# A change to a kernel

A Trainium2 kernel in Tile. Each change is traced through the code before it is run; then its result is given, and at the end why.

## The inputs

From the reference program:

~~~python
D_MODEL = 1024
BATCH = 1
SEQ = 512
DEPTH = 1
HEAD_DIM = 64
HEADS_PER_GROUP = 4
ATTN_PAIRS = ((128, 1), (512, 4), (2048, 16))
N_GROUPS = 3
N_ATTN_HEADS = N_GROUPS * HEADS_PER_GROUP
ATTN_WIDTH = N_ATTN_HEADS * HEAD_DIM
ATTN_OUT_WIDTH = HEADS_PER_GROUP * HEAD_DIM
ATTN_BLOCK = 128
ALIBI_MAX_EXP = 8.0
CONF_WIDTH = 768
CONF_KERNEL = 31
SC_WIDTH = 768
SC_KERNEL = 3
N_BRANCHES = 3
D_FF = 2816
FFN_KERNEL = 3
NORM_EPS = 1e-6
IN_WIDTHS = (ATTN_WIDTH, ATTN_WIDTH, ATTN_WIDTH, CONF_WIDTH, CONF_WIDTH, SC_WIDTH, SC_WIDTH, SC_WIDTH, N_BRANCHES * D_MODEL)
IN_WIDTH = 3 * ATTN_WIDTH + 2 * CONF_WIDTH + 3 * SC_WIDTH + N_BRANCHES * D_MODEL
kernel_name = 'hybrid_dilated_attn_conformer_shortconv_block'
_first_inputs = setup_inputs
_narrow_inputs = setup_inputs
~~~

The reference program's inputs, by name, type and shape:

~~~text
x: float32 [1, 512, 1024]
norm1_g: float32 [1, 1024]
w_in: float32 [1, 1024, 9216]
conf_dw_w: float32 [1, 31, 768]
conf_dw_b: float32 [1, 768]
conf_ln_g: float32 [1, 768]
conf_ln_b: float32 [1, 768]
w_conf_out: float32 [1, 768, 1024]
sc_dw_w: float32 [1, 3, 768]
w_sc_out: float32 [1, 768, 1024]
w_attn_out: float32 [1, 256, 1024]
w_o: float32 [1, 1024, 1024]
norm2_g: float32 [1, 1024]
w_up: float32 [1, 1024, 5632]
ffn_dw_w: float32 [1, 3, 5632]
w_down: float32 [1, 2816, 1024]
final_g: float32 [1024]
~~~

## The kernel

This version passes the check below.

~~~python
from collections import deque
from contextlib import ExitStack
import numpy as np
import concourse.bass as bass
import concourse.tile as tile
from concourse import mybir
from concourse._compat import with_exitstack
F32 = mybir.dt.float32
F32R = mybir.dt.float32r
AF = mybir.ActivationFunctionType
ALU = mybir.AluOpType
AX = mybir.AxisListType
P = 128
D = 1024
S = 512
KD = D // P
HEADS = 4
HD = 64
CONF = 768
KC = CONF // P
CONF_K = 31
DFF = 2816
KF = DFF // P
EPS = 1e-6
NEG = -1e30
N_HEADS_ALL = 12
UNIT = 8
N_UNITS = 1280
WARM = 10
GAP = 1
BUSY, FREE = 1.9, 3.0
G1, G2 = 0, 8
CW = 16
CB = CW + KC * CONF_K
LG = CB + KC
LB = LG + KC
SW = LB + KC
FW = SW + KC * 3
NPAR = FW + 2 * KF * 3
BRANCHES = (("w_sc_out", 2, KC), ("w_attn_out", 0, 2), ("w_conf_out", 1, KC))
def weight_units():
    aw = CONF // P
    a0, g0 = 18, 18 + aw
    b0, c0, x0 = 30, 36, 42
    gate0 = 48
    u = []
    for j in range(KC):
        for k in range(KD):
            u += [("w_in", k, a0 + j), ("w_in", k, g0 + j)]
    for g in range(3):
        for m in (0, 6):
            for p in range(2):
                u += [("w_in", k, m + 2 * g + p) for k in range(KD)]
        if g == 0:
            for k in range(KD):
                u += [("w_in", k, 12 + p) for p in range(2)]
    for k in range(KD):
        u += [("w_in", k, 14 + p) for p in range(4)]
    for j in range(KC):
        for m in (c0, x0, b0):
            u += [("w_in", k, m + j) for k in range(KD)]
    for name, br, n in BRANCHES:
        for s in range(KD + 1):
            if s < KD:
                u += [("w_in", k, gate0 + br * KD + s) for k in range(KD)]
            if s >= 1:
                u += [(name, k, s - 1) for k in range(n)]
    for j in range(KD):
        u += [("w_o", k, j) for k in range(KD)]
    for j in range(KF):
        for m in (j, KF + j):
            u += [("w_up", k, m) for k in range(KD)]
    for k in range(KF):
        u += [("w_down", k, c) for c in range(KD)]
    assert len(u) == N_UNITS
    return u
def score_bias():
    slopes = np.exp2(-8.0 * np.arange(1, N_HEADS_ALL + 1, dtype=np.float32) / np.float32(N_HEADS_ALL)).astype(np.float32)
    i = np.arange(P)
    out = np.zeros((4, P, 512), np.float32)
    q, k = i[:, None], np.arange(256)[None, :]
    steps = q + P - k
    ok = (steps >= 0) & (steps <= 128)
    for p in range(2):
        for h in range(2):
            b = np.where(ok, -(slopes[2 * p + h] * steps.astype(np.float32)), np.float32(NEG))
            out[p, :, h * 256 : (h + 1) * 256] = b
    s1 = i[:, None] - i[None, :]
    s2 = s1 // 4
    ok1 = (s1 >= 0) & (s1 <= 128)
    ok2 = (s1 >= 0) & (s2 <= 128) & (s1 % 4 == 0)
    for p in range(2):
        for h in range(2):
            b1 = np.where(ok1, -(slopes[4 + 2 * p + h] * (s1 * 4).astype(np.float32)), np.float32(NEG))
            b2 = np.where(ok2, -(slopes[8 + 2 * p + h] * (s2 * 16).astype(np.float32)), np.float32(NEG))
            out[2 + p, :, h * 256 : h * 256 + 128] = b1
            out[2 + p, :, h * 256 + 128 : (h + 1) * 256] = b2
    return out
def selector():
    s = np.zeros((4, 256), np.float32)
    for h in range(4):
        s[h, (h // 2) * 128 + (h % 2) * 64 : (h // 2) * 128 + (h % 2) * 64 + 64] = 1.0
    return s
@with_exitstack
def trunk(ctx: ExitStack, tc: tile.TileContext, xT, wts, par, bias, sel, ident, fg, out):
    nc = tc.nc
    cp = ctx.enter_context(tc.tile_pool(name="cp", bufs=1))
    wp = ctx.enter_context(tc.tile_pool(name="wp", bufs=3))
    tp = ctx.enter_context(tc.tile_pool(name="tp", bufs=62))
    sp = ctx.enter_context(tc.tile_pool(name="sp", bufs=2))
    pp = ctx.enter_context(tc.tile_pool(name="pp", bufs=8, space=bass.MemoryType.PSUM))
    V, A, T = nc.vector, nc.scalar, nc.tensor
    def t512(dt=F32, name="t", w=512):
        return tp.tile([P, w], dt, tag="t", name=name)
    def ps512(name="ps"):
        return pp.tile([P, 512], F32, tag="ps", name=name)
    chunks = {}
    def prep(c, pieces=1, load=True, work=True):
        n = UNIT * P // pieces
        cut = [slice(i * n, (i + 1) * n) for i in range(pieces)]
        if load:
            w32 = wp.tile([P, UNIT * P], F32, tag="w32", name=f"w32_{c}", bufs=4)
            hi = wp.tile([P, UNIT * P], F32R, tag="whi", name=f"whi_{c}", bufs=WB)
            lo = wp.tile([P, UNIT * P], F32R, tag="wlo", name=f"wlo_{c}", bufs=WB)
            for s in cut:
                nc.sync.dma_start(w32[:, s], wts[c][:, s])
            chunks[c] = (hi, lo)
            w32s[c] = w32
        if work:
            hi, lo = chunks[c]
            for s in cut:
                w_split(c, s)
    w32s = {}
    def w_split(c, s):
        hi, lo = (q[:, s] for q in chunks[c])
        A.copy(hi, w32s[c][:, s])
        V.tensor_tensor(out=lo, in0=w32s[c][:, s], in1=hi.bitcast(F32), op=ALU.subtract)
    WB = 4
    AHEAD = 2
    state = {"unit": 0, "prepped": 0}
    def take(n=1):
        u = state["unit"]
        c, o = divmod(u, UNIT)
        assert o + n <= UNIT
        while state["prepped"] <= min(c + AHEAD, N_UNITS // UNIT - 1):
            prep(state["prepped"])
            state["prepped"] += 1
        state["unit"] += n
        hi, lo = chunks[c]
        return hi[:, o * P : (o + n) * P], lo[:, o * P : (o + n) * P]
    def mm3(ps, w, x, first, last):
        T.matmul(ps, w[0], x[0], start=first, stop=False)
        T.matmul(ps, w[0], x[1], start=False, stop=False)
        T.matmul(ps, w[1], x[0], start=False, stop=last)
    ones32 = cp.tile([P, P], F32, name="ones32")
    V.memset(ones32, 1.0)
    ones = cp.tile([P, P], F32R, name="ones")
    A.copy(ones, ones32)
    zero = t512(F32R, "zero")
    V.memset(zero.bitcast(F32), 0.0)
    warm = ps512("warm")
    for _ in range(WARM):
        T.matmul(warm, zero[:, :P], zero, start=True, stop=True)
    par_sb = cp.tile([P, NPAR], F32, name="par_sb")
    def pc(i):
        return par_sb[:, i : i + 1]
    xts = [t512(name=f"xT{k}") for k in range(KD)]
    def load_x(k, eng=nc.sync):
        eng.dma_start(xts[k], xT[k])
    prep(0, 2, work=False)
    load_x(0, nc.scalar)
    nc.scalar.dma_start(par_sb, par)
    load_x(1)
    load_x(2)
    load_x(3)
    prep(1, 1, work=False)
    for k in range(4, KD):
        load_x(k)
    state["prepped"] = 2
    ident_sb = cp.tile([P, P], F32, name="ident_sb")
    nc.sync.dma_start(ident_sb, ident)
    sel32 = cp.tile([4, 256], F32, name="sel32")
    nc.sync.dma_start(sel32, sel)
    sel_sb = cp.tile([4, 256], F32R, name="sel_sb")
    def split(src, name, hi_scale=None):
        hi = t512(F32R, name + "h")
        lo = t512(F32R, name + "l")
        if hi_scale is None:
            A.copy(hi, src)
            V.tensor_tensor(out=lo, in0=src, in1=hi.bitcast(F32), op=ALU.subtract)
        else:
            A.activation(hi, src, AF.Copy, scale=hi_scale)
            V.scalar_tensor_tensor(out=lo, in0=src, scalar=hi_scale, in1=hi.bitcast(F32), op0=ALU.mult, op1=ALU.subtract)
        return hi, lo
    def tt(out, a, b, op):
        V.tensor_tensor(out=out, in0=a, in1=b, op=op)
    def sumup(parts, name):
        acc = t512(name=name + "acc")
        tt(acc, parts[0], parts[1], ALU.add)
        for q in parts[2:]:
            tt(acc, acc, q, ALU.add)
        return split(acc, name + "s")
    def colsum(hi, lo, name):
        ps = ps512(name + "ps")
        T.matmul(ps, ones, hi, start=True, stop=False)
        T.matmul(ps, ones, lo, start=False, stop=True)
        return ps
    def rsqrt_of(ps, n, name):
        a = t512(name=name + "a")
        V.tensor_scalar(out=a, in0=ps, scalar1=1.0 / n, scalar2=EPS, op0=ALU.mult, op1=ALU.add)
        y = t512(name=name + "y")
        A.activation(y, a, AF.Sqrt)
        r = t512(name=name + "r")
        V.reciprocal(out=r, in_=y)
        A.activation(y, r, AF.Square)
        V.scalar_tensor_tensor(out=y, in0=y, scalar=-0.5, in1=a, op0=ALU.mult, op1=ALU.mult)
        V.scalar_tensor_tensor(out=r, in0=y, scalar=1.5, in1=r, op0=ALU.add, op1=ALU.mult)
        return r
    class Queue:
        def __init__(self):
            self.q = deque()
        def add(self, fn, cost=0.7):
            self.q.append((cost, fn))
        credit = 0.0
        def run(self, budget):
            self.credit += budget
            while self.q and self.credit > 0:
                cost, fn = self.q.popleft()
                fn()
                self.credit -= cost
        def drain(self):
            self.run(1e9)
    due = {}
    now = [0]
    starts = deque()
    def later(n, fn):
        due.setdefault(now[0] + n, []).append(fn)
    def slot():
        now[0] += 1
        for fn in due.pop(now[0], ()):
            fn()
        if starts:
            starts.popleft()()
        conv.run(BUSY if due else FREE)
    xg = []
    for k in range(KD):
        w_split(k // 4, slice(k % 4 * 256, (k % 4 + 1) * 256))
        xg.append(split(xts[k], f"xg{k}", pc(G1 + k)))
    A.copy(sel_sb, sel32)
    box = {}
    def squares():
        sq = []
        for k in range(KD):
            q = t512(name=f"sq{k}")
            A.activation(q, xts[k], AF.Square)
            sq.append(q)
        return sumup(sq, "n1")
    def hn_of(k):
        def fn():
            y = t512(name=f"hy{k}")
            V.scalar_tensor_tensor(out=y, in0=xts[k], scalar=pc(G1 + k), in1=box["r1"], op0=ALU.mult, op1=ALU.mult)
            hn[k] = split(y, f"hn{k}")
        return fn
    hn = [None] * KD
    conv = Queue()
    apad = []
    cacc = [None] * KC
    def conf_in(j):
        pa, pg = ps512(f"pa{j}"), ps512(f"pg{j}")
        for k in range(KD):
            wa, wg = take(), take()
            mm3(pa, wa, xg[k], k == 0, k == KD - 1)
            mm3(pg, wg, xg[k], k == 0, k == KD - 1)
        return pa, pg
    def conf_gate(j, pa, pg):
        r1 = box["r1"]
        g = t512(name=f"cg{j}")
        tt(g, pg, r1, ALU.mult)
        A.activation(g, g, AF.Sigmoid)
        a = t512(name=f"ca{j}", w=512 + CONF_K - 1)
        V.memset(a[:, : CONF_K - 1], 0.0)
        av = a[:, CONF_K - 1 :]
        tt(av, pa, r1, ALU.mult)
        tt(av, av, g, ALU.mult)
        apad.append(a)
    def conv_tasks(j):
        def first():
            cacc[j] = t512(name=f"cc{j}")
            V.tensor_scalar(out=cacc[j], in0=apad[j][:, 0:512], scalar1=pc(CW + j * CONF_K), scalar2=pc(CB + j), op0=ALU.mult, op1=ALU.add)
        def tap(t):
            return lambda: V.scalar_tensor_tensor(
                out=cacc[j], in0=apad[j][:, t : t + 512], scalar=pc(CW + j * CONF_K + t), in1=cacc[j], op0=ALU.mult, op1=ALU.add
            )
        return [first] + [tap(t) for t in range(1, CONF_K)]
    conf = [None] * KC
    def ln_tasks():
        def mean_sum():
            parts = sumup(cacc, "lm")
            later(2, lambda: mean(parts))
        def mean(parts):
            ps = colsum(*parts, "lm")
            box["mu"] = t512(name="mu")
            A.activation(box["mu"], ps, AF.Copy, scale=1.0 / CONF)
            for i in range(3):
                later(1 + i, lambda i=i: centre(i))
        def centre(i):
            for j in (2 * i, 2 * i + 1):
                tt(cacc[j], cacc[j], box["mu"], ALU.subtract)
                q = t512(name=f"lq{j}")
                A.activation(q, cacc[j], AF.Square)
                box[f"lq{j}"] = q
            if i == 2:
                later(1, var_sum)
        def var_sum():
            parts = sumup([box[f"lq{j}"] for j in range(KC)], "lv")
            later(2, lambda: var(parts))
        def var(parts):
            box["lr"] = rsqrt_of(colsum(*parts, "lv"), CONF, "lv")
            for i in range(3):
                later(1 + i, lambda i=i: done(i))
        def done(i):
            for j in (2 * i, 2 * i + 1):
                tt(cacc[j], cacc[j], box["lr"], ALU.mult)
                y = t512(name=f"cy{j}")
                A.activation(y, cacc[j], AF.Silu, scale=pc(LG + j), bias=pc(LB + j))
                conf[j] = split(y, f"cf{j}")
        conv.add(mean_sum, 5)
    def perm(ap):
        return ap.rearrange("p (i c) -> p c i", c=4)
    def qk_tile(name, permuted):
        ps = ps512(name)
        for k in range(KD):
            mm3(ps, take(), hn[k], k == 0, k == KD - 1)
        hi, lo = t512(F32R, name + "h"), t512(F32R, name + "l")
        if permuted:
            v4 = lambda t: t.rearrange("p (c i) -> p c i", c=4)
            A.copy(v4(hi), perm(ps))
            tt(v4(lo), perm(ps), v4(hi.bitcast(F32)), ALU.subtract)
        else:
            A.copy(hi, ps)
            tt(lo, ps, hi.bitcast(F32), ALU.subtract)
        return hi, lo
    vt = {}
    U = {}
    stats = {}
    def v_tiles(s, n):
        w = []
        for k in range(KD):
            w.append(take(n // P))
        for t in range(4):
            ps = ps512(f"pv{s}{t}")
            for k in range(KD):
                if s == 0:
                    xh, xl = (q[:, t * P : (t + 1) * P] for q in hn[k])
                else:
                    xh, xl = (perm(q)[:, t] for q in hn[k])
                wh, wl = w[k]
                T.matmul(ps[:, :n], xh, wh, start=k == 0, stop=False)
                T.matmul(ps[:, :n], xl, wh, start=False, stop=False)
                T.matmul(ps[:, :n], xh, wl, start=False, stop=k == KD - 1)
            hi, lo = t512(F32R, f"v{s}{t}h"), t512(F32R, f"v{s}{t}l")
            A.copy(hi[:, :n], ps[:, :n])
            tt(lo[:, :n], ps[:, :n], hi[:, :n].bitcast(F32), ALU.subtract)
            vt[s, t] = (hi, lo)
            if s or t % 2:
                slot()
    def block(s, t, p, qk, nm, l):
        n = 128 if (s == 0 and t == 0) else 256
        sc = t512(name=f"sc{s}{t}{p}")
        scv = sc[:, : 2 * n].rearrange("p (h k) -> p h k", h=2)
        bv = bias_sb[2 * s + p].rearrange("p (h k) -> p h k", h=2)[:, :, 256 - n :]
        for h in range(2):
            ps = ps512(f"psc{s}{t}{p}{h}")
            rows = slice(h * HD, (h + 1) * HD)
            qs = slice(t * P, (t + 1) * P)
            ks = slice(max(t - 1, 0) * P, (t + 1) * P) if s == 0 else qs
            for i, (q, k) in enumerate(qk):
                o = ps[:, :n] if s == 0 else ps[:, i * P : (i + 1) * P]
                qh, ql = q[p][0][rows, qs], q[p][1][rows, qs]
                kh, kl = k[p][0][rows, ks], k[p][1][rows, ks]
                T.matmul(o, qh, kh, start=True, stop=False)
                T.matmul(o, qh, kl, start=False, stop=False)
                T.matmul(o, ql, kh, start=False, stop=True)
            V.scalar_tensor_tensor(out=scv[:, h], in0=ps[:, :n], scalar=HD**-0.5, in1=bv[:, h], op0=ALU.mult, op1=ALU.add)
        c0 = t * 4 + p * 2
        V.tensor_reduce(out=nm[:, c0 : c0 + 2], in_=scv, op=ALU.max, axis=AX.X, negate=True)
        for h in range(2):
            A.activation(scv[:, h], scv[:, h], AF.Exp, bias=nm[:, c0 + h : c0 + h + 1], accum_out=l[:, c0 + h : c0 + h + 1])
        later(GAP, lambda: block_t(s, t, p, n, sc, scv))
    def block_t(s, t, p, n, sc, scv):
        pt = ps512(f"pt{s}{t}{p}")
        nb = n // P
        for h in range(2):
            for b in range(nb):
                T.transpose(pt[:, (b * 2 + h) * P : (b * 2 + h + 1) * P], scv[:, h, b * P : (b + 1) * P], ident_sb)
        w = nb * 256
        hi, lo = t512(F32R, f"pth{s}{t}{p}"), t512(F32R, f"ptl{s}{t}{p}")
        A.copy(hi[:, :w], pt[:, :w])
        tt(lo[:, :w], pt[:, :w], hi[:, :w].bitcast(F32), ALU.subtract)
        later(1, lambda: block_v(s, t, p, nb, hi, lo))
    def block_v(s, t, p, nb, hi, lo):
        po = ps512(f"po{s}{t}{p}")
        for b in range(nb):
            if s == 0:
                vv, co = vt[0, max(t - 1, 0) + b], p * P
            else:
                vv, co = vt[1, t], b * 256 + p * P
            vh, vl = (q[:, co : co + P] for q in vv)
            bs = slice(b * 256, (b + 1) * 256)
            T.matmul(po[:, :256], vh, hi[:, bs], start=b == 0, stop=False)
            T.matmul(po[:, :256], vh, lo[:, bs], start=False, stop=False)
            T.matmul(po[:, :256], vl, hi[:, bs], start=False, stop=b == nb - 1)
        for h in range(2):
            rows = slice(h * HD, (h + 1) * HD)
            if s == 0:
                A.copy(U[s, p][rows, t * P : (t + 1) * P], po[rows, h * P : (h + 1) * P])
            else:
                A.copy(perm(U[s, p][rows])[:, t], po[rows, h * P : (h + 1) * P])
        if (s, t, p) == (1, 3, 1):
            later(1, combine_rows)
    def attn_tasks(s, qk):
        nm = sp.tile([P, 16], F32, tag=f"nm{s}", name=f"nm{s}")
        l = sp.tile([P, 16], F32, tag=f"l{s}", name=f"l{s}")
        stats[s] = (nm, l)
        for p in range(2):
            U[s, p] = t512(name=f"U{s}{p}")
        for t in range(4):
            for p in range(2):
                starts.append(lambda t=t, p=p: block(s, t, p, qk, nm, l))
    oT = [None, None]
    def combine_rows():
        rows = {}
        for i, nm in enumerate(("m", "l")):
            for s in range(2):
                ps = ps512(f"st{nm}{s}")
                for t in range(4):
                    T.transpose(ps[0:4, t * P : (t + 1) * P], stats[s][i][:, t * 4 : (t + 1) * 4], ident_sb)
                r = t512(name=f"row{nm}{s}")[0:4]
                if s == 0:
                    A.copy(r, ps[0:4])
                else:
                    A.copy(perm(r), ps[0:4].rearrange("p (c i) -> p c i", c=4))
                rows[nm, s] = r
        mn = t512(name="mn")[0:4]
        tt(mn, rows["m", 0], rows["m", 1], ALU.min)
        e = {}
        den = t512(name="den")[0:4]
        for s in range(2):
            d = rows["m", s]
            tt(d, mn, d, ALU.subtract)
            A.activation(d, d, AF.Exp)
            e[s] = d
            tt(rows["l", s], rows["l", s], d, ALU.mult)
        tt(den, rows["l", 0], rows["l", 1], ALU.add)
        V.reciprocal(out=den, in_=den)
        f = {}
        for s in range(2):
            tt(e[s], e[s], den, ALU.mult)
            hi, lo = t512(F32R, f"fh{s}")[0:4], t512(F32R, f"fl{s}")[0:4]
            A.copy(hi, e[s])
            tt(lo, e[s], hi.bitcast(F32), ALU.subtract)
            f[s] = (hi, lo)
        for p in range(2):
            later(3 + p, lambda p=p: combine_out(f, p))
    def combine_out(f, p):
        if True:
            for s in range(2):
                ps = ps512(f"F{s}{p}")
                T.matmul(ps, sel_sb[:, p * P : (p + 1) * P], f[s][0], start=True, stop=False)
                T.matmul(ps, sel_sb[:, p * P : (p + 1) * P], f[s][1], start=False, stop=True)
                tt(U[s, p], ps, U[s, p], ALU.mult)
            tt(U[0, p], U[0, p], U[1, p], ALU.add)
            oT[p] = split(U[0, p], f"oT{p}")
    short = [None] * KC
    def sc_in(j):
        pt = []
        for n in "cxb":
            ps = ps512(f"p{n}{j}")
            for k in range(KD):
                mm3(ps, take(), hn[k], k == 0, k == KD - 1)
            slot()
            pt.append(ps)
            if n == "c":
                c = t512(name=f"sc_c{j}")
                A.copy(c, ps)
            elif n == "x":
                tt(c, ps, c, ALU.mult)
                y = t512(name=f"sc_y{j}")
                A.activation(y, c, AF.Copy, scale=pc(SW + 3 * j + 2))
                for t in (1, 0):
                    d = 2 - t
                    V.scalar_tensor_tensor(
                        out=y[:, d:], in0=c[:, : 512 - d], scalar=pc(SW + 3 * j + t), in1=y[:, d:], op0=ALU.mult, op1=ALU.add
                    )
            else:
                tt(y, ps, y, ALU.mult)
                short[j] = split(y, f"sh{j}")
    got = {}
    for j in range(KC):
        got[j] = conf_in(j)
        if j == 0:
            parts = squares()
            continue
        if j == 1:
            box["r1"] = rsqrt_of(colsum(*parts, "n1"), D, "n1")
        for i in (0, 1) if j == 1 else (j,):
            conf_gate(i, *got[i])
        if j < 5:
            for k in (2 * j - 2, 2 * j - 1):
                hn_of(k)()
        if j % 2 == 1:
            for a, b in zip(conv_tasks(j - 1), conv_tasks(j)):
                conv.add(a)
                conv.add(b)
        conv.run(2.1)
    ln_tasks()
    bias_sb = []
    for i in range(4):
        t = t512(name=f"bias{i}")
        nc.sync.dma_start(t, bias[i])
        bias_sb.append(t)
    def qk_pair(g):
        out = []
        for m in "qk":
            o = []
            for p in range(2):
                o.append(qk_tile(f"{m}{g}{p}", g > 0))
                slot()
            out.append(o)
        return out
    qk0 = qk_pair(0)
    v_tiles(0, 256)
    attn_tasks(0, [qk0])
    qk12 = [qk_pair(1), qk_pair(2)]
    v_tiles(1, 512)
    attn_tasks(1, qk12)
    for j in range(KC):
        sc_in(j)
    mixed = [None] * KD
    def gate(j, br):
        ps = ps512(f"gt{j}{br}")
        for k in range(KD):
            mm3(ps, take(), hn[k], k == 0, k == KD - 1)
        g = t512(name=f"sg{j}{br}")
        A.activation(g, ps, AF.Sigmoid)
        return g
    def merge(j, br, g):
        ps = ps512(f"mo{j}{br}")
        x = {0: oT, 1: conf, 2: short}[br]
        for k in range(len(x)):
            mm3(ps, take(), x[k], k == 0, k == len(x) - 1)
        tt(g, ps, g, ALU.mult)
        if mixed[j] is None:
            mixed[j] = g
        else:
            tt(mixed[j], mixed[j], g, ALU.add)
        if br == BRANCHES[-1][1]:
            mixed[j] = split(mixed[j], f"mx{j}")
    for _, br, n in BRANCHES:
        if br == 0:
            assert oT[1] is not None
        if br == 1:
            assert conf[-1] is not None
        for s in range(KD + 1):
            if s < KD:
                g = gate(s, br)
                slot()
            if s >= 1:
                merge(s - 1, br, before)
                if n > 2:
                    slot()
            before = g
    assert not due
    xr = []
    for k in range(KD):
        t = t512(name=f"xr{k}")
        nc.sync.dma_start(t, xT[k])
        xr.append(t)
    xg2 = []
    sq2 = []
    x1 = []
    for j in range(KD):
        ps = ps512(f"wo{j}")
        for k in range(KD):
            mm3(ps, take(), mixed[k], k == 0, k == KD - 1)
        tt(xr[j], ps, xr[j], ALU.add)
        x1.append(xr[j])
        xg2.append(split(xr[j], f"xh{j}", pc(G2 + j)))
        q = t512(name=f"s2{j}")
        A.activation(q, xr[j], AF.Square)
        sq2.append(q)
        if j == 1:
            acc2 = t512(name="acc2")
            tt(acc2, sq2[0], sq2[1], ALU.add)
        elif j > 1:
            tt(acc2, acc2, q, ALU.add)
    h2 = [None] * KD
    x1t = [[None, None] for _ in range(4)]
    n2s = split(acc2, "n2s")
    def norm2():
        hi, lo = n2s
        ps = ps512("n2ps")
        T.matmul(ps, ones, hi, start=True, stop=False)
        T.matmul(ps, ones, lo, start=False, stop=True)
        box["r2"] = rsqrt_of(ps, D, "n2")
    def h2_of(k):
        y = t512(name=f"h2y{k}")
        V.scalar_tensor_tensor(out=y, in0=x1[k], scalar=pc(G2 + k), in1=box["r2"], op0=ALU.mult, op1=ALU.mult)
        h2[k] = split(y, f"h2{k}")
    def x1_rows(t, hf):
        ps = ps512(f"xt{t}{hf}")
        for i in range(4):
            T.transpose(ps[:, i * P : (i + 1) * P], x1[hf * 4 + i][:, t * P : (t + 1) * P], ident_sb)
        o = t512(name=f"x1t{t}{hf}")
        A.copy(o, ps)
        x1t[t][hf] = o
    RAW = 3
    ff = [None] * KF
    def up_mm(j, m, x):
        ps = ps512(f"up{m}{j}")
        for k in range(KD):
            mm3(ps, take(), x[k], k == 0, k == KD - 1)
        return ps
    def up_conv(j, m, ps, raw):
        w = FW + 3 * (m * KF + j)
        c = t512(name=f"uc{m}{j}")
        if raw:
            u = t512(name=f"uu{m}{j}")
            tt(u, ps, box["r2"], ALU.mult)
            ps = u
        A.activation(c, ps, AF.Copy, scale=pc(w + 2))
        for t in (1, 0):
            d = 2 - t
            V.scalar_tensor_tensor(out=c[:, d:], in0=ps[:, : 512 - d], scalar=pc(w + t), in1=c[:, d:], op0=ALU.mult, op1=ALU.add)
        return c
    KEEP = 3
    def f_split(k, hf):
        hi = t512(F32R, f"fh{k}{hf}")
        s = slice(hf * 256, (hf + 1) * 256)
        A.copy(hi[:, :256], ff[k][:, s])
        lo = hi[:, 256:]
        tt(lo, ff[k][:, s], hi[:, :256].bitcast(F32), ALU.subtract)
        return hi[:, :256], lo
    order = list(range(KF - 1, KF - 1 - KEEP, -1)) + list(range(KF - KEEP))
    use = [(k, 0) for k in range(KF)] + [(k, 1) for k in order]
    parts = {}
    def f_parts(n):
        for i in range(len(parts), min(n + 3, len(use))):
            parts[i] = f_split(*use[i])
        return parts[n]
    for j in range(KF):
        raw = j < RAW
        pss = []
        for m in range(2):
            pss.append(up_mm(j, m, xg2 if raw else h2))
            if j == m == 0:
                norm2()
        cs = [up_conv(j, m, pss[m], raw) for m in range(2)]
        A.activation(cs[0], cs[0], AF.Silu)
        f = t512(name=f"ff{j}")
        tt(f, cs[0], cs[1], ALU.mult)
        ff[j] = f
        if j == KF - 2:
            f_parts(0)
        if j < RAW:
            for k in range(j * KD // RAW, (j + 1) * KD // RAW):
                h2_of(k)
        elif j < RAW + 8:
            x1_rows((j - RAW) // 2, (j - RAW) % 2)
    fg_sb = [t512(name=f"fg{h}") for h in range(2)]
    for h in range(2):
        nc.sync.dma_start(fg_sb[h], fg[:, h * 512 : (h + 1) * 512].broadcast_to([P, 512]))
    base = state["unit"] // UNIT
    state["unit"] = None
    def wd(k):
        c = base + k
        while state["prepped"] <= min(c + AHEAD, N_UNITS // UNIT - 1):
            prep(state["prepped"])
            state["prepped"] += 1
        return chunks[c]
    def down(ps, f, w, t, first, last, pieces, which):
        fh, fl = (q[:, t * P : (t + 1) * P] for q in f)
        for i in which:
            h, a, n = pieces[i]
            wh, wl = (q[:, h * 512 + a : h * 512 + a + n] for q in w)
            o = ps[i][:, :n]
            T.matmul(o, fh, wh, start=first, stop=False)
            T.matmul(o, fl, wh, start=False, stop=False)
            T.matmul(o, fh, wl, start=False, stop=last)
    def rows_of(t, sums):
        a = sp.tile([P, 1], F32, tag="fa", name=f"fa{t}")
        r = sp.tile([P, 1], F32, tag="fr", name=f"fr{t}")
        z = sp.tile([P, 1], F32, tag="fz", name=f"fz{t}")
        tt(a, sums[0], sums[1], ALU.add)
        for q in sums[2:]:
            tt(a, a, q, ALU.add)
        V.tensor_scalar(out=a, in0=a, scalar1=1.0 / D, scalar2=EPS, op0=ALU.mult, op1=ALU.add)
        A.activation(z, a, AF.Sqrt)
        V.reciprocal(out=r, in_=z)
        tt(z, r, r, ALU.mult)
        V.scalar_tensor_tensor(out=z, in0=z, scalar=-0.5, in1=a, op0=ALU.mult, op1=ALU.mult)
        V.scalar_tensor_tensor(out=r, in0=z, scalar=1.5, in1=r, op0=ALU.add, op1=ALU.mult)
        return r
    HALVES = ((0, 0, 512), (1, 0, 512))
    THIRDS = ((0, 0, 512), (1, 0, 256), (1, 256, 256))
    def residual(t, n, ps, piece):
        h, a, w = piece
        q = x1t[t][h][:, a : a + w]
        tt(q, ps[n][:, :w], q, ALU.add)
        ss = sp.tile([P, 1], F32, tag=f"ss{n}", name=f"ss{t}{n}")
        junk = t512(name=f"jk{t}{n}")
        A.activation(junk[:, :w], q, AF.Square, accum_out=ss)
        return ss
    def finish(t, sums, pieces):
        h = pieces[0][0]
        tt(x1t[t][h], x1t[t][h], fg_sb[h], ALU.mult)
        r = rows_of(t, sums)
        for n, (h, a, w) in enumerate(pieces):
            q, g = x1t[t][h][:, a : a + w], fg_sb[h][:, a : a + w]
            if n == 0:
                A.activation(q, q, AF.Copy, scale=r)
            else:
                V.scalar_tensor_tensor(out=q, in0=q, scalar=r, in1=g, op0=ALU.mult, op1=ALU.mult)
            c = h * 512 + a
            nc.sync.dma_start(out[t * P : (t + 1) * P, c : c + w], q)
    acc = [[ps512(f"dn{t}{h}") for h in range(2)] for t in range(2)]
    for k in range(KF):
        f, w = f_parts(k), wd(k)
        for t in range(2):
            down(acc[t], f, w, t, k == 0, k == KF - 1, HALVES, range(2))
    for t in range(2):
        finish(t, [residual(t, n, acc[t], x) for n, x in enumerate(HALVES)], HALVES)
    acc = [[ps512(f"dn{2 + t}{h}") for h in range(2 + t)] for t in range(2)]
    def again(i):
        if i < KF and i not in done:
            done.add(i)
            prep(base + order[i])
    done = set(range(KEEP))
    tail = []
    for i, k in enumerate(order):
        for n in range(i, i + AHEAD + 1):
            again(n)
        f, w = f_parts(KF + i), chunks[base + k]
        if i < KF - KEEP:
            for t in range(2):
                pieces = THIRDS if t else HALVES
                down(acc[t], f, w, t, i == 0, False, pieces, range(len(pieces)))
        else:
            tail.append((f, w))
    for t in range(2):
        sums = []
        pieces = THIRDS if t else HALVES
        for n, x in enumerate(pieces):
            for i, (f, w) in enumerate(tail):
                down(acc[t], f, w, t, False, i == KEEP - 1, pieces, (n,))
            sums.append(residual(2 + t, n, acc[t], x))
        finish(2 + t, sums, pieces)
def pack_weights(a):
    mats = {n: a[n][0] for n in ("w_in", "w_conf_out", "w_sc_out", "w_attn_out", "w_o", "w_up", "w_down")}
    units = weight_units()
    out = np.empty((N_UNITS // UNIT, P, UNIT, P), np.float32)
    for i, (m, k, c) in enumerate(units):
        out[i // UNIT, :, i % UNIT, :] = mats[m][k * P : (k + 1) * P, c * P : (c + 1) * P]
    return out.reshape(N_UNITS // UNIT, P, UNIT * P)
def pack_params(a):
    def rows(v):
        return np.asarray(v).reshape(-1, P).T
    def taps(w):
        k, c = w.shape
        return np.transpose(w.reshape(k, c // P, P), (2, 1, 0)).reshape(P, -1)
    cols = [
        rows(a["norm1_g"][0]),
        rows(a["norm2_g"][0]),
        taps(a["conf_dw_w"][0]),
        rows(a["conf_dw_b"][0]),
        rows(a["conf_ln_g"][0]),
        rows(a["conf_ln_b"][0]),
        taps(a["sc_dw_w"][0]),
        taps(a["ffn_dw_w"][0]),
    ]
    return np.ascontiguousarray(np.concatenate(cols, axis=1))
def kernel(**inputs):
    import concourse.bacc as bacc
    from concourse.bass_utils import run_bass_kernel_spmd
    a = {k: np.asarray(v) for k, v in inputs.items()}
    arrays = {
        "xT": np.ascontiguousarray(a["x"][0].T).reshape(KD, P, S),
        "wts": pack_weights(a),
        "par": pack_params(a),
        "bias": score_bias(),
        "sel": selector(),
        "ident": np.eye(P, dtype=np.float32),
        "fg": np.ascontiguousarray(a["final_g"]).reshape(1, D),
    }
    nc = bacc.Bacc("TRN2", target_bir_lowering=False, num_devices=1)
    args = [nc.dram_tensor(n, v.shape, F32, kind="ExternalInput").ap() for n, v in arrays.items()]
    out = nc.dram_tensor("out", (S, D), F32, kind="ExternalOutput").ap()
    with tile.TileContext(nc) as tc:
        trunk(tc, *args, out)
    r = run_bass_kernel_spmd(nc, [arrays], core_ids=[0])
    return r.results[0]["out"].reshape(1, S, D)
~~~

## The check

Each version is built for the chip and then run in the instruction-level simulator with its race detector on. The run must end, and the outputs must be finite and agree with the reference within bounds. A version can fail by a data race, a semaphore race, a deadlock, NaN or inf, wrong values, a read of memory that it has not written, or a refusal by the build. The simulator fills memory that was never written with NaN and refuses most reads of bytes that still belong to an earlier tile. Tile gives a tile its slot at its first write; tiles of one tag take their slots in the order in which the code first writes them, while other ready work may be reordered; a deadlock over slots is found when the kernel is built.

## Change 1, to the kernel above

~~~diff
--- before.py
+++ after.py
@@ -27,6 +27,7 @@
 UNIT = 8
 N_UNITS = 1280
 WARM = 10
+LATE = 0
 GAP = 1
 BUSY, FREE = 1.9, 3.0
 G1, G2 = 0, 8
@@ -226,7 +227,9 @@
             self.credit += budget
             while self.q and self.credit > 0:
                 cost, fn = self.q.popleft()
+                tc.cur_priority += LATE
                 fn()
+                tc.cur_priority -= LATE
                 self.credit -= cost
         def drain(self):
             self.run(1e9)
@@ -795,7 +798,7 @@
     nc = bacc.Bacc("TRN2", target_bir_lowering=False, num_devices=1)
     args = [nc.dram_tensor(n, v.shape, F32, kind="ExternalInput").ap() for n, v in arrays.items()]
     out = nc.dram_tensor("out", (S, D), F32, kind="ExternalOutput").ap()
-    with tile.TileContext(nc) as tc:
+    with tile.TileContext(nc, linearize=True) as tc:
         trunk(tc, *args, out)
     r = run_bass_kernel_spmd(nc, [arrays], core_ids=[0])
     return r.results[0]["out"].reshape(1, S, D)
~~~

### Trace

1. Hunks, in diff order.
 - `LATE = 0` is a new module constant; no memory is touched.
 - `tc.cur_priority += LATE` and `-= LATE` around `fn()` in `Queue.run` affect the conv tasks (tag `t` tiles and the colsum work they schedule); no shape, tag or index changes.
 - `tile.TileContext(nc, linearize=True)` touches the ordering of every instruction, hence when tags `t`, `ps`, `w32`, `whi`, `wlo` can reuse slots.

2. The priority hunk. Does shifting the priority alter any order? `LATE` is 0, so both additions leave the number as it was, and `fn()` runs exactly as before. `trunk` receives `tc` as an argument, and `Queue.run` is nested inside it, so the name resolves by closure. The attribute itself is not defined in the printed lines; nothing printed contradicts it. This hunk moves no instruction.

3. The `linearize` hunk. By its name, the instructions are laid out in the order in which the code writes them, instead of being picked from ready work. The definition is not printed. Dataflow alone cannot break: each read in code order follows its write (for example `par_sb` is loaded before `split(xts[k], ..., pc(G1 + k))`, and `A.copy(sel_sb, sel32)` follows the DMA). The remaining question is slots: does code order ever first-write a tile while every slot of its tag is held by a tile whose last reader is written later? Other ready work passing the blocked write would rescue that; a linear order would not.

4. Weight slots in ordinary use. `whi` and `wlo` have `bufs=WB`, 4 each. `take` in chunk c calls `prep` through c + `AHEAD` = c + 2. In `conf_in` each take is followed at once by `mm3`. First trips: chunks 0 and 1 are prepared early, and the take of unit 0 prepares 2. On entering chunk 3, `prep(5)` needs a slot, with 3 and 4 held and 2 already read by earlier-written matmuls. Three live chunks fit in four slots. `mm3(ps, take(), ...)` in `qk_tile`, `sc_in`, `gate`, `merge` and `up_mm` has the same form.

5. `v_tiles(0, 256)` takes before it multiplies: `for k in range(KD): w.append(take(n // P))`. Units before it: 6·8·2 = 96 for conf, then 4·8 = 32 for group 0, giving 128, so chunk 16 with offset 0. Sixteen units are chunks 16 and 17. Preparation reaches 17 + 2 = 19. Live chunks 16, 17, 18, 19 number four, which fits exactly.

6. `v_tiles(1, 512)`: 128 + 16 = 144, plus groups 1 and 2 at 32 units each gives 208, so chunk 26 with offset 0. Each k takes 4 units; eight takes cover chunks 26 to 29, all before the first matmul.
 - k = 0, chunk 26: `prep(28)`. Held: 26, 27, 28.
 - k = 2, chunk 27: `prep(29)`. Held: 26, 27, 28, 29, all four.
 - k = 4, chunk 28: `prep(30)`, whose `A.copy(hi, w32s[c][:, s])` first-writes `whi_30`.
 - k = 6, chunk 29: `prep(31)`, the same again.
 The oldest holder, `whi_26`, is still to be read by `T.matmul(ps[:, :n], xh, wh, ...)` at k = 0 and 1 for every t from 0 to 3, all written after the take loop. So `whi_30` needs a slot freed only by t = 3's matmuls, which come later in code order.

7. Does something close this? In the version before, the copy into `whi_30` can wait while the `pv` matmuls and the `A.copy(hi[:, :n], ps[:, :n])` evacuations go ahead as ready work, freeing chunk 26. Under a linear order those matmuls stand behind the blocked copy, and the copy stands behind them through the slot. That is a cycle, independent of timing. `w32` is no help: its four slots free after each `w_split`, but `whi` and `wlo` do not.

8. Remaining places. The `t` tag with 62 slots comes near its limit around `qk_pair(2)`: `hn` 16, `qk0` 8, `vt` 8, `qk12` 16, `bias` 4, `U` 2, plus conv tiles and block temporaries. An overflow there would also be a slot cycle, so it gives the same kind of failure. In the last pass, `again(n)` re-prepares three ahead at most, within four slots.

9. Weighing. No write is moved ahead of its data, so races and wrong values are not expected. The certain fault is five `whi` tiles wanted in four slots at `prep(30)`, with release behind the blocked write. The forecast is a deadlock over slots, found while the kernel is built; the doubt lies only in the unprinted meaning of `linearize`.

Verdict before the run: it deadlocks (chance of passing: 12 in 100).

### Result

The version deadlocked.

~~~text
DeadlockException: Deadlock detected!
Tile whi_30_1528 (needed by I-1531, InstTensorCopy from kernel.py::137) is waiting for a slot of tag 'whi' of pool 'wp' (bufs=4); all of that tag's slots are held by whi_26_1377, whi_27_1446, whi_28_1516, whi_29_1522.
If the tiles on a line above must be live at the same time, raise bufs= for their tag or give some of them another tag.
  line 801, in kernel: with tile.TileContext(nc, linearize=True) as tc:
~~~

## Trying a fix

Steps 6 and 7 found this fault: whi_30 waits for one of the 4 slots that whi_26 to whi_29 hold until `v_tiles(1, 512)` multiplies. A repair can keep chunks 30 and 31 out of its take loop; only those takes have n = 4, so `take` is the narrow place.

~~~diff
--- before.py
+++ after.py
@@ -144,5 +144,6 @@
         c, o = divmod(u, UNIT)
         assert o + n <= UNIT
-        while state["prepped"] <= min(c + AHEAD, N_UNITS // UNIT - 1):
+        ahead = AHEAD if n < 4 else 0
+        while state["prepped"] <= min(c + ahead, N_UNITS // UNIT - 1):
             prep(state["prepped"])
             state["prepped"] += 1
~~~

The take loop now prepares nothing beyond chunk 29, so `whi`, `wlo` and `w32` never need a fifth slot; `sc_in` then prepares 30 to 32 after the last `pv` matmul is written. No memory is added. The risk is a hidden overflow of tag `t`: counted in code order, `sc_in` beside the second attention blocks peaks near 59 of 62, and the later phases stay lower. PSUM stays within 8, so passing is likely. Chance of passing: 84 in 100.

The patched version passed the check.

The run confirms that four slots suffice in linear order once the take loop prepares nothing ahead, and that no second slot fault was hidden; it was not run on a chip. The patch cures the fault and keeps `linearize=True`. It gives up all look-ahead in the take loop: chunks 28 and 29 are prepared only when entered, 30 and 31 at the first take of `sc_in`. `v_tiles`, taking and multiplying one k at a time, is another place to mend.

## Why change 1 failed

The check's stated rule decides it: a first write needs a slot whose earlier tile has had its last use, and in a linear order those uses must be written before it. In the passing kernel the same loop stood, but other ready work could be reordered, so the `pv` matmuls could free chunk 26 while the copy waited. With `LATE = 0`, `linearize=True` is the only change with an effect.

On a chip. The build stops while the instructions are being ordered, so no program exists and nothing reaches a chip.

The trace in hindsight. The forecast was right, by the true cause; steps 6 and 7 decided it.

Step 8's bound on `again(n)`, "three ahead at most", is loose: `range(i, i + AHEAD + 1)` covers i, i + 1 and i + 2, so two ahead, three chunks with the current one. Step 1 puts "the colsum work they schedule" under the priority shift; `mean` and `var` are passed to `later` and run by `slot()`, outside those lines. Step 4 says that in `conf_in` each take is followed at once by `mm3`; `wa, wg = take(), take()` takes two first, which is harmless because such a pair never crosses a chunk.

Steps 3 and 7 rested on the unprinted meaning of `linearize`, which the results support. Step 8's doubt over the 62 slots of tag `t` around `qk_pair(2)` did not come true, and the patched version, still linear, passed the code after that point as well.

To carry over. When a change pins Tile to code order, check each tag for loops that take several tiles before their readers are written, and count the live tiles, prefetched ones included, against `bufs` at each first write.
